# A change to a kernel

A Trainium2 kernel in Tile. Each change is traced through the code before it is run; then its result is given, and at the end why.

## The inputs

From the reference program:

~~~python
D_MODEL = 1024
BATCH = 1
SEQ = 512
DEPTH = 2
GRID_W = 64
CTX_LEN = 256
FNET_GROUPS = 4
FNET_GROUP_DIM = 128
FNET_WIDTH = FNET_GROUPS * FNET_GROUP_DIM
NA_HEADS = 8
NA_HEAD_DIM = 64
NA_WIDTH = NA_HEADS * NA_HEAD_DIM
NA_KH = 8
NA_KW = 16
NA_SCALE = NA_HEAD_DIM ** -0.5
MLA_HEADS = 8
MLA_Q_LORA = 256
MLA_KV_LORA = 128
MLA_NOPE_DIM = 64
MLA_ROPE_DIM = 32
MLA_V_DIM = 64
MLA_WIDTH = MLA_HEADS * MLA_V_DIM
MLA_SCALE = (MLA_NOPE_DIM + MLA_ROPE_DIM) ** -0.5
ATTN_BLOCK = 128
ROPE_BASE = 10000.0
N_BRANCH = 3
BRANCH_DIM = 512
FFN_HIDDEN = -(-8 * D_MODEL // (3 * 256)) * 256
NORM_EPS = 1e-5
DEEPNORM_ALPHA = (2 * DEPTH) ** 0.25
DEEPNORM_BETA = (8 * DEPTH) ** -0.25
IN_SIZES = (FNET_WIDTH, NA_WIDTH, NA_WIDTH, NA_WIDTH, MLA_Q_LORA, MLA_KV_LORA, MLA_ROPE_DIM, N_BRANCH * D_MODEL)
IN_DIM = int(sum(IN_SIZES))
IN_OFFSETS = [int(v) for v in np.cumsum(IN_SIZES)[:-1]]
DEPTH_2 = 1
HEAD_DIM = 64
BLOCK = 128
SWA_Q_HEADS = 8
SWA_KV_HEADS = 2
WINDOW = 128
def setup_inputs(seed=0):
    out = dict(first_inputs(seed))
    for name, value in second_inputs(seed + 1).items():
        if name != "x":
            out[name + "_2"] = value
    return out
def setup_inputs(seed=0):
    import zlib
    import numpy as np
    out = dict(_drawn_inputs(seed))
    spreads = {}
    factors = {'mla_q_norm_g': 8.0,
     'mla_kv_norm_g': 8.0,
     'w_qr': 3.197,
     'na_rpb': 8.0,
     'lru_ba_2': 27.328,
     'lru_bx_2': 6.132,
     'b_router_group_2': 4.522,
     'b_router_expert_2': 8.0}
    for name, (base, spread) in spreads.items():
        noise = np.random.default_rng([zlib.crc32(name.encode()), seed]).standard_normal(out[name].shape)
        drawn = base * np.exp(spread * noise) if base else spread * noise
        out[name] = jnp.asarray(drawn.astype(out[name].dtype))
    for name, factor in factors.items():
        out[name] = (out[name] * factor).astype(out[name].dtype)
    return out
~~~

## The kernel

This version passes the check below. Parts that the changes do not touch are left out, as marked.

~~~python
from contextlib import contextmanager
import numpy as np
import concourse.bass as bass
import concourse.tile as tile
from concourse import mybir
from concourse._compat import with_exitstack
F32 = mybir.dt.float32
F16 = mybir.dt.float16
BF16 = mybir.dt.bfloat16
I32 = mybir.dt.int32
U32 = mybir.dt.uint32
AF = mybir.ActivationFunctionType
# ... lines 13 to 15 left out
D = 1024
KD = 8
NL = 512
NCX = 256
# ... lines 20 to 26 left out
HI, LO = 0, 1
WS = 64.0
AS = 8.0
# ... lines 30 to 33 left out
CW = 64.0
# ... lines 35 to 48 left out
class Net:
    def __init__(self, ctx, tc, I, out):
        self.ctx, self.tc, self.nc, self.I, self.out = ctx, tc, tc.nc, I, out
# ... lines 52 to 54 left out
        self.xp = ent(tc.tile_pool(name="xp", bufs=1))
        self.sm = ent(tc.tile_pool(name="sm", bufs=2))
        self.wst = ent(tc.tile_pool(name="wst", bufs=4))
        self.w16 = ent(tc.tile_pool(name="w16", bufs=8))
        self.wmod = ent(tc.tile_pool(name="wmod", bufs=2))
# ... lines 60 to 63 left out
    def open_x(self):
        self.xpool = self.tc.tile_pool(name="xres", bufs=1, side="right", reuse_waits="tile")
        xp = self.xpool.__enter__()
# ... lines 67 to 82 left out
        nc, cp, I = self.nc, self.cp, self.I
# ... lines 84 to 100 left out
    def split(self, w, src, n, pool=False):
        nc = self.nc
        nc.scalar.activation(w[:, HI], src, AF.Copy, scale=WS)
        if pool:
            nc.gpsimd.tensor_scalar(src, src, WS, 0.0, op0=ALU.mult, op1=ALU.add)
            nc.gpsimd.tensor_tensor(w[:, LO], src, w[:, HI], op=ALU.subtract)
            return
        nc.vector.scalar_tensor_tensor(w[:, LO], src, WS, w[:, HI], ALU.mult, ALU.subtract)
    def load_w(self, ap, nk, ncol, dest=None):
        n = nk * ncol
        assert n <= 1056
        st = self.wst.tile([128, 1056], F32, tag="wst", name="wst")
        self.nc.sync.dma_start(st[:, :n].rearrange("p (k c) -> p k c", k=nk), ap)
        if dest is None:
            w = self.w16.tile([128, 2, 1056], F16, tag="w16", name="w16")
            self.split(w[:, :, :n], st[:, :n], n)
            return w[:, :, :n].rearrange("p t (k c) -> p t k c", k=nk)
        self.nc.scalar.activation(dest[:, HI], st[:, :n].rearrange("p (k c) -> p k c", k=nk), AF.Copy, scale=WS)
        self.nc.vector.scalar_tensor_tensor(dest[:, LO], st[:, :n].rearrange("p (k c) -> p k c", k=nk), WS,
                                            dest[:, HI], ALU.mult, ALU.subtract)
        return dest
    def mm3(self, outs, lhs, rhs, first=True, last=True):
        mm = self.nc.tensor.matmul
        n = len(lhs)
        for k in range(n):
            s, e = first and k == 0, last and k == n - 1
            for j, o in enumerate(outs):
                mm(o, lhs[k][HI], rhs[j][k][HI], start=s, stop=False)
            for j, o in enumerate(outs):
                mm(o, lhs[k][HI], rhs[j][k][LO], start=False, stop=False)
            for j, o in enumerate(outs):
                self.last_mm = mm(o, lhs[k][LO], rhs[j][k][HI], start=False, stop=e)
    def hilo(self, dst, src, scale):
        nc = self.nc
        nc.scalar.activation(dst[0], src, AF.Copy, scale=scale)
        nc.vector.scalar_tensor_tensor(dst[1], src, scale, dst[0], ALU.mult, ALU.subtract)
# ... lines 137 to 218 left out
        st = fetch(0)
# ... lines 220 to 252 left out
    def mod_cols(self, row, g, cols, bias, mod):
        nc = self.nc
        pt = self.one()
# ... lines 256 to 298 left out
        nc, I = self.nc, self.I
# ... lines 300 to 326 left out
    def ln_pool(self, name):
        with self.tc.tile_pool(name=name, bufs=2, reuse_waits="tile") as self.lp:
# ... lines 329 to 331 left out
        ps = self.one()
# ... lines 333 to 342 left out
        st = self.lp.tile([128, 512], F32, tag="row", name="lnst", bufs=1)
# ... lines 344 to 347 left out
    def ln_chunk(self, x, t0, n, apply, between=None):
# ... lines 349 to 356 left out
        more = ()
        for r, op in ((mu[:, :n], ALU.subtract), (rs, ALU.mult)):
            for k in range(0, KD, 2):
                xs = x[:, k:k + 2, t0:t0 + n]
                nc.vector.tensor_tensor(xs, xs, r[:, None, :].to_broadcast([128, 2, n]), op=op)
            if between and op == ALU.subtract:
                more = (between(x, t0, n, rs),)
        apply(x, t0, n, *more)
    def mod_apply(self, x, t0, n, a, G, B, m, al, save=True, share=False):
# ... lines 366 to 380 left out
        def residual():
            for kt in range(KD):
                xs = x[:, kt, t0:t0 + n]
# ... lines 384 to 393 left out
    def new_a(self):
        self.aL = self.xp.tile([128, 2, KD, NL], F16, tag="aL", name="aL")
        self.aC = self.xp.tile([128, 2, KD, NCX], F16, tag="aC", name="aC")
    def run(self):
        I, v, tc = self.I, self.v, self.tc
# ... lines 399 to 406 left out
        with tc.tile_pool(name="lnin", bufs=2) as lp:
            with tc.tile_pool(name="wmod0", bufs=8) as self.wmod:
# ... lines 409 to 423 left out
        for l in range(DEPTH):
# ... lines 425 to 427 left out
            if not self.last:
# ... lines 429 to 431 left out
                pool = tc.tile_pool(name="ln20", bufs=2, side="right", reuse_waits="tile")
                self.lp = pool.__enter__()
                with tc.tile_pool(name="mvs", bufs=1, side="right", reuse_waits="tile") as self.mv:
# ... lines 435 to 457 left out
    def spans(self, ps, ctx=None, rows=slice(0, 128)):
# ... lines 459 to 462 left out
    def mixer(self, mod):
        nc, tc, I, l, v = self.nc, self.tc, self.I, self.l, self.v
        T = NL if self.last else NT
        self.T = T
        with tc.tile_pool(name=f"mix{l}", bufs=1, reuse_waits="tile") as mp:
# ... lines 468 to 471 left out
            with tc.tile_pool(name=f"fn{l}", bufs=1, reuse_waits="tile") as fp:
                self.fnet(fp, yf)
            with tc.tile_pool(name=f"na{l}", bufs=2, reuse_waits="tile") as ap:
# ... lines 475 to 486 left out
            with tc.tile_pool(name=f"mq{l}", bufs=1, reuse_waits="tile") as qp:
                lat = self.mla_latents(qp)
                with tc.tile_pool(name=f"ml{l}", bufs=2, reuse_waits="tile") as ap:
# ... lines 490 to 504 left out
            with tc.tile_pool(name=f"so{l}", bufs=1, reuse_waits="tile") as op, self.ln_pool(f"ln1{l}"):
# ... lines 506 to 509 left out
                wx = op.tile([128, 4, 2, KD, 128], F16, name="wo")
                wo = [self.load_w(I["w_out"][l, :, 128 * b:128 * b + 128].rearrange("(k p) c -> p k c", p=128), KD, 128,
                                  wx[:, b - 4] if b >= 4 else None) for b in range(KD)]
                self.held = []
                for x, a, t0, n, m, y0 in self.chunks():
                    rhs = [[(self.pair(k)[:, HI, y0:y0 + n], self.pair(k)[:, LO, y0:y0 + n]) for k in range(KD)]]
                    for k0 in (0, 4):
                        ps = self.big()
                        for q in range(4):
                            w = wo[k0 + q]
                            self.mm3([ps[:, 256 * q:256 * q + 256]], [(w[:, HI, k], w[:, LO, k]) for k in range(KD)],
# ... lines 521 to 528 left out
    def branch(self, b, yT, blk, split=False):
        nc, I, l, T = self.nc, self.I, self.l, self.T
        ys = [yT[:, :, :, 0:NL]] + ([] if self.last else [yT[:, :, :, NL:NT]])
        st = {}
        def gate(m):
            kt = 2 * blk + m
            if m == 0:
                st["w"] = self.load_w(I["w_branch"][l, b, :, 256 * blk:256 * blk + 256].rearrange(
                    "(k p) c -> p k c", p=128), 4, 256)
            wg = self.load_w(self.w_cols(2464 + 1024 * b + 128 * kt, 128), KD, 128)
# ... lines 539 to 542 left out
        def proj(m):
# ... lines 544 to 552 left out
            if split:
                s = self.pair(kt)
                self.hilo((s[:, 0], s[:, 1]), self.acc[:, kt + 1], 0.5 * AS * INV)
# ... lines 556 to 559 left out
    def spread(self, fills, work, n0, n1):
        n = n1 - n0
        for i, f in enumerate(work):
            fills.setdefault(n0 + i * n // len(work), []).append(f)
# ... lines 564 to 576 left out
    def fnet(self, fp, yT):
        nc, I, T = self.nc, self.I, self.T
        ctx = not self.last
        W = T + (2 if ctx else 1)
# ... lines 581 to 589 left out
        for g in range(4):
            w = self.load_w(self.w_cols(128 * g, 128), KD, 128)
# ... lines 592 to 594 left out
            nc.scalar.activation(f, ps[:, :T], AF.Copy, scale=1.0 / WS)
            z = fp.tile([128, W], F32, tag="fz32", name="fz32", bufs=2)
# ... lines 597 to 607 left out
            h = fp.tile([128, 2, W], F16, tag="fz", name="fz", bufs=4)
            self.hilo((h[:, 0], h[:, 1]), z, 1.0)
            fz.append(h)
        if self.late:
            self.late[0]()
        for g in range(4):
            h = fz[g]
            ps = self.big()
            for i in range(T // 128):
                odd = (i // 2 if i < 4 else i) % 2
                c, k = slice(128 * i, 128 * i + 128), slice(128 * odd, 128 * odd + 128)
                self.mm3([ps[:, c]], [(h[:, HI, c], h[:, LO, c])], [[(cd[:, HI, k], cd[:, LO, k])]])
            self.mm3([ps[:, T:W]], [(cd[:, HI, 0:128], cd[:, LO, 0:128])], [[(h[:, HI, T:W], h[:, LO, T:W])]])
            pt = fp.tile([128, 2, T], F16, tag="fp", name="fp", bufs=2)
            self.hilo((pt[:, 0], pt[:, 1]), ps[:, :T], 1.0 / CS)
# ... lines 623 to 628 left out
            for j, (t0, m, mat) in enumerate(((0, 2, cn), (512, 1, cc)) if ctx else ((0, 2, cn),)):
                nk = 128 * m + 1
                py = self.one()
                for o, c in ((0, slice(0, nk)), (128 * m, slice(nk, 256 * m))):
                    q = [slice(t0 + o + 128 * i, t0 + o + 128 * i + 128) for i in range(m)]
                    self.mm3([py[:, c]], [(pt[:, HI, k], pt[:, LO, k]) for k in q],
# ... lines 635 to 643 left out
                if m == 2:
                    parts = ((0, 252, slice(8, 260), slice(511, 259, -1)), (252, 3, slice(1, 4), slice(7, 4, -1)))
                    nc.vector.tensor_copy(y[:, 0:5:4], cp[:, 255:257])
                else:
                    parts = ((0, 127, slice(513, 640), slice(767, 640, -1)),)
# ... lines 649 to 652 left out
            self.hilo((yT[:, 0, g], yT[:, 1, g]), y, 1.0)
# ... lines 654 to 656 left out
    def turn_rows(self, pool, P, nh, ntile):
        nc = self.nc
        n = nh * ntile * 128
        p16 = pool.tile([128, 2, n], F16, tag="p16", name="p16", bufs=2)
# ... lines 661 to 663 left out
        hi, lo = (p16[:, t].rearrange(pat, **kw) for t in (HI, LO))
        nc.scalar.activation(hi, P, AF.Copy)
        nc.vector.tensor_tensor(lo, P, hi, op=ALU.subtract)
        for t in (HI, LO):
            nc.sync.dma_start_transpose(out=ph[:, t].rearrange("p (b q) -> p b q", q=128), in_=p16[:, t])
        return ph
    def times_v(self, ph, nh, ntile, vs, O):
        for h in range(nh):
            lhs, rhs = [], []
            for j in range(ntile):
                o = 128 * (ntile * h + j)
                lhs.append((ph[:, HI, o:o + 128], ph[:, LO, o:o + 128]))
                rhs.append(vs(h, j))
            self.mm3([O(h)], lhs, [rhs])
# ... lines 678 to 685 left out
    def finish_pair(self, O, y, dst):
        self.nc.tensor.transpose(O[:, 256:384], y.rearrange("p h d -> p (h d)"), self.ident)
        self.hilo(dst, O[:, 256:384], 1.0)
    def project_v(self, vt, w, tiles, ncol):
        ps = self.big()
        i0, ni = tiles[0], len(tiles)
        for i in tiles:
            a, c = (self.aL, 128 * i) if i < 4 else (self.aC, 128 * (i - 4))
            lhs = [(a[:, HI, k, c:c + 128], a[:, LO, k, c:c + 128]) for k in range(KD)]
            rhs = [(w[:, HI, k], w[:, LO, k]) for k in range(KD)]
            self.mm3([ps[:, 256 * (i - i0):256 * (i - i0) + ncol]], lhs, [rhs])
        src = ps.rearrange("p (i c) -> p i c", c=256)[:, :ni, :ncol]
        self.hilo((vt[:, 0, i0:i0 + ni], vt[:, 1, i0:i0 + ni]), src, 1.0 / WS)
    def na_prep(self, ap, pr, out):
        nc, I, l, T = self.nc, self.I, self.l, self.T
        SC = 0.125 / (AS * AS)
        c0 = 128 * pr
        st = {}
        def make_q():
            wq = self.load_w(self.w_cols(512 + c0, 128), KD, 128)
# ... lines 706 to 708 left out
            self.hilo((q[:, 0], q[:, 1]), ps[:, :T], 1.0 / WS)
        def make_k():
            wk = self.load_w(self.w_cols(1024 + c0, 128), KD, 128)
# ... lines 712 to 714 left out
            self.hilo((k[:, 0], k[:, 1]), ps[:, :NT], 1.0 / WS)
        def make_v(part):
            if part == 0:
                st["wv"] = self.load_w(self.w_cols(1536 + c0, 128), KD, 128)
# ... lines 719 to 731 left out
    def na(self, ap, yT, pr, pre):
        SC = 0.125 / (AS * AS)
        out = [self.na_unit(ap, pre, pr, i, (yT[:, 0, pr, 128 * i:128 * i + 128], yT[:, 1, pr, 128 * i:128 * i + 128]),
                            SC) for i in range(4)]
        if not self.last:
            for i in range(2):
                t = NL + 128 * i
                out.append(self.ctx_unit(ap, pre, pr, i, (yT[:, 0, pr, t:t + 128], yT[:, 1, pr, t:t + 128]), SC))
        return out
    def na_unit(self, ap, pre, pr, i, dst, SC):
# ... lines 742 to 746 left out
        tq = slice(128 * i, 128 * i + 128)
        for h in range(2):
            r = slice(64 * h, 64 * h + 64)
            lhs = [(q[r, HI, tq], q[r, LO, tq])]
            for o, c in ((0, m0), (256, NL)):
                self.mm3([Sv[:, h, o:o + 256]], lhs, [[(k[r, HI, c:c + 256], k[r, LO, c:c + 256])]])
# ... lines 753 to 767 left out
        def vs(h, j):
            c = slice(64 * h, 64 * h + 64)
# ... lines 770 to 787 left out
    def ctx_unit(self, ap, pre, pr, i, dst, SC):
# ... lines 789 to 795 left out
        tq = slice(NL + 128 * i, NL + 128 * i + 128)
        for h in range(2):
            qh, kh = qk[h]
            self.mm3([Sv[:, h]], [(qh[:, HI, tq], qh[:, LO, tq])], [[(kh[:, HI, NL:NT], kh[:, LO, NL:NT])]])
# ... lines 800 to 805 left out
        def vs(h, j):
            c = slice(64 * h, 64 * h + 64)
# ... lines 808 to 813 left out
    def mla_latents(self, qp):
        nc, tc, I, l, T = self.nc, self.tc, self.I, self.l, self.T
# ... lines 816 to 821 left out
        pool = tc.tile_pool(name=f"mlp{l}", bufs=1, reuse_waits="tile")
        pp = pool.__enter__()
        def normed(ps_list, nt, dst, g):
            pm = self.big()
            raw = []
            for j, ps in enumerate(ps_list):
# ... lines 828 to 835 left out
                raw.append(c)
# ... lines 837 to 839 left out
            for j, c in enumerate(raw):
                nc.vector.scalar_tensor_tensor(c[:, :nt], c[:, :nt], g[:, j:j + 1], rs, ALU.mult, ALU.mult)
                self.hilo((dst[:, 0, j], dst[:, 1, j]), c[:, :nt], 1.0)
        ps_q = []
        for m in range(2):
            w = self.load_w(self.w_cols(2048 + 128 * m, 128), KD, 128)
            ps = self.big()
            self.dense(w, self.acts(), range(KD), None, 0, outs=self.spans(ps))
            ps_q.append(ps)
        normed(ps_q, T, cqn, gq)
        w = self.load_w(self.w_cols(2304, 128), KD, 128)
        ps = self.big()
        self.dense(w, self.acts(True), range(KD), None, 0, outs=self.spans(ps, True))
        normed([ps], NT, ckn, gkv)
        w = self.load_w(I["w_kr"][l].rearrange("(k p) c -> p k c", p=128), KD, 64)
        ps = self.big()
        lhs = [(w[:, HI, k], w[:, LO, k]) for k in range(KD)]
        rhs = [[(a[:, HI, k], a[:, LO, k]) for k in range(KD)] for a in self.acts(True)]
        self.mm3(self.spans(ps, True, slice(0, 64)), lhs, rhs)
# ... lines 859 to 861 left out
        self.hilo((krn[:, 0], krn[:, 1]), kr, 1.0)
        pool.__exit__(None, None, None)
        return cqn, ckn, krn
    def mla_prep(self, ap, pr, out, cqn, ckn, krn):
        nc, I, l, T = self.nc, self.I, self.l, self.T
        st = {}
        def make_kv():
            wkv = self.load_w(I["w_ukv"][l, pr][:, None], 1, 256)
            pk = self.big()
            self.mm3(self.spans(pk, True), [(wkv[:, HI, 0, 0:128], wkv[:, LO, 0, 0:128])],
                     [[(ckn[:, HI, 0, 0:NL], ckn[:, LO, 0, 0:NL])], [(ckn[:, HI, 0, NL:], ckn[:, LO, 0, NL:])]])
            st["k"] = []
            for h in range(2):
                kh = ap.tile([96, 2, NT], F16, tag="kh", name="kh", bufs=4)
                self.hilo((kh[0:64, 0], kh[0:64, 1]), pk[64 * h:64 * h + 64, :NT], 1.0 / WS)
                nc.gpsimd.dma_start(kh[64:96], krn)
                st["k"].append(kh)
            vt = st["v"] = ap.tile([128, 2, 6, 128], F16, tag="vm", name="vm")
            pv = self.big()
            for i in range(6):
                t = slice(128 * i, 128 * i + 128)
                self.mm3([pv[:, t]], [(ckn[:, HI, 0, t], ckn[:, LO, 0, t])],
                         [[(wkv[:, HI, 0, 128:256], wkv[:, LO, 0, 128:256])]])
            self.hilo((vt[:, 0], vt[:, 1]), pv[:, :NT].rearrange("p (i c) -> p i c", c=128), AS / WS)
        def make_q(h):
            if h == 0:
                st["w"] = self.load_w(I["w_q"][l, :, 256 * pr:256 * pr + 256].rearrange("(k p) c -> p k c", p=128), 2,
# ... lines 889 to 895 left out
            nc.scalar.activation(q32[0:64], pq[0:64, :NL], AF.Copy, scale=1.0 / WS)
            self.rope(q32[64:96], pq[64:96, :NL], pq[96:128, :NL], 64, 1.0 / WS)
            self.hilo((qh[:, 0, :NL], qh[:, 1, :NL]), q32, 1.0)
            if not self.last:
                self.hilo((qh[:, 0, NL:], qh[:, 1, NL:]), pq[0:96, NL:NT], 1.0 / WS)
            st["q"].append(qh)
# ... lines 902 to 904 left out
    def mla(self, ap, yT, pr, pre):
# ... lines 906 to 911 left out
        if not self.last:
            for i in range(2):
                t = NL + 128 * i
                out.append(self.ctx_unit(ap, pre, pr, i, (yT[:, 0, pr, t:t + 128], yT[:, 1, pr, t:t + 128]), SC))
        return out
    def rope(self, dst, x, xs, p0, scale):
        nc = self.nc
        nc.vector.tensor_tensor(xs, xs, self.ctab[p0 + 32:p0 + 64], op=ALU.mult)
        nc.vector.scalar_tensor_tensor(dst, x, scale, self.ctab[p0:p0 + 32], ALU.mult, ALU.mult)
        nc.vector.scalar_tensor_tensor(dst, xs, scale, dst, ALU.mult, ALU.add)
    def mla_head(self, ap, pre, pr, i, h, sh, dst, SC):
# ... lines 923 to 926 left out
        tq = slice(128 * i, 128 * i + 128)
        qh, kh = qk[h]
        S = self.big()
        self.mm3([S[:, 0:NL], S[:, NL:NT]], [(qh[:, HI, tq], qh[:, LO, tq])],
# ... lines 931 to 939 left out
        c = slice(64 * h, 64 * h + 64)
# ... lines 941 to 945 left out
    def ffn(self, S2, mod):
        nc, tc, I, l, T, v = self.nc, self.tc, self.I, self.l, self.T, self.v
        parts = (8, 8, 6)
        K1, KL = sum(parts[:-1]), parts[-1]
        with tc.tile_pool(name=f"ff{l}", bufs=1, reuse_waits="tile") as fp:
            hs = []
            wr = fp.tile([128, 2, KL, D], F16, name="wr")
            segs = [slice(0, NL)] + ([] if self.last else [slice(NL, NT)])
            for blk in range(KF):
                c = slice(128 * blk, 128 * blk + 128)
                wg = self.load_w(I["w_ffn_gate"][l, :, c].rearrange("(k p) c -> p k c", p=128), KD, 128)
                pg = self.big()
                wu = self.load_w(I["w_ffn_up"][l, :, c].rearrange("(k p) c -> p k c", p=128), KD, 128)
# ... lines 959 to 971 left out
                nc.vector.scalar_tensor_tensor(t, t, 0.5 * AS * INV * INV, pu[:, :T], ALU.mult, ALU.mult)
                h = fp.tile([128, 2, T], F16, tag="h", name="h", bufs=10)
                nc.scalar.copy(h[:, 0], t)
                nc.vector.tensor_tensor(h[:, 1], t, h[:, 0], op=ALU.subtract)
                hs.append(h)
# ... lines 977 to 979 left out
                if blk + 1 in (parts[0], K1):
                    k0 = 0 if blk + 1 == parts[0] else parts[0]
                    kn = blk + 1 - k0
                    for kt in range(KD):
                        w = self.load_w(I["w_ffn_down"][l, 128 * k0:128 * (k0 + kn), 128 * kt:128 * kt + 128].rearrange(
# ... lines 985 to 988 left out
                        self.mm3(self.spans(ps), lhs, rhs)
# ... lines 990 to 998 left out
            for b in range(KL):
                k = K1 + b
                self.load_w(I["w_ffn_down"][l, 128 * k:128 * k + 128, None, :], 1, D, wr[:, :, b:b + 1])
            for x, a, t0, n, m, y0 in self.chunks():
                for hh in range(2):
                    ps = self.big()
                    for q in range(4):
                        kt = 4 * hh + q
                        c = slice(128 * kt, 128 * kt + 128)
                        lhs = [(wr[:, HI, k, c], wr[:, LO, k, c]) for k in range(KF - K1)]
                        rhs = [(hs[K1 + k][:, HI, y0:y0 + n], hs[K1 + k][:, LO, y0:y0 + n]) for k in range(KF - K1)]
                        self.mm3([ps[:, 256 * q:256 * q + 256]], lhs, [rhs])
# ... lines 1011 to 1039 left out
        ps = self.one()
# ... lines 1041 to 1043 left out
    def natural(self, x, t0, n, v):
# ... lines 1045 to 1056 left out
        for kt in range(KD):
# ... lines 1058 to 1061 left out
            nc.scalar.copy(hi, cols(t))
            nc.vector.tensor_tensor(lo, cols(t), hi, op=ALU.subtract)
    def mod2(self):
        nc, I = self.nc, self.I
        cp = self.bp2 = self.ctx.enter_context(self.tc.tile_pool(name="b2", bufs=1, reuse_waits="tile"))
        self.rows = {g: cp.tile([128, 512], F32, name=f"mrow{g}") for g in (1, 2)}
        self.rd = self.tc.dram_tile([4, D], F32, name="mod_rows")
        self.modB = cp.tile([128, 48, 1], F32, name="mod2")
        self.bg = self.modvec_sums(I["w_mod_2"], (2,), self.v("b_mod2"), self.modB,
                                   lambda: [self.xp.tile([128, 2, 1024], F32, tag="aC", name="mv2")[:, 0]],
                                   keep=self.rows)
    def mod2_end(self):
        nc, tc, I, cp = self.nc, self.tc, self.I, self.bp2
        self.Am = self.affine("Am", self.v("norm_mix"), None, self.modB, 0, 1, 1)
        self.hd = tc.dram_tile([NL, D], F32, name="h_rows")
        self.yd = tc.dram_tile([2 * NL, D], F32, name="y_rows")
# ... lines 1078 to 1081 left out
    def router_consts(self):
        nc, I, cp = self.nc, self.I, self.bp2
        st = cp.tile([128, KD, 20], F32, name="rst")
# ... lines 1085 to 1087 left out
        ps = self.one()
# ... lines 1089 to 1094 left out
        nc.vector.tensor_tensor(st, st, G.to_broadcast([128, KD, 20]), op=ALU.mult)
        self.wr = cp.tile([128, 2, KD, 20], F16, name="wr")
        self.split(self.wr, st, KD * 20)
# ... lines 1098 to 1105 left out
    def mod_rows(self):
        nc, I = self.nc, self.I
        b = self.sm.tile([128, 512], F32, tag="mrow", name="bmrow", bufs=1)
        for g in (1, 2):
# ... lines 1110 to 1113 left out
            if g == 1:
                nc.vector.tensor_scalar(h, h, INV, None, op0=ALU.mult)
                nc.vector.tensor_scalar(r[64:128], r[64:128], AS, None, op0=ALU.mult)
            else:
                nc.gpsimd.dma_start(b, I["bmod_rows"][2])
                nc.vector.tensor_scalar(h, h, 1.0, AS, op0=ALU.add, op1=ALU.mult)
# ... lines 1120 to 1123 left out
    def bcast_rows(self, lp, tp):
        nc, I = self.nc, self.I
        bc = []
        for i in range(4):
            t = self.wmod.tile([128, D], F32, tag="wmod", name="brow") if i < 2 else \
                (tp, lp)[i - 2].tile([128, D], F32, name=f"brow{i}", bufs=1)
            nc.sync.dma_start(t, self.rd[i].partition_broadcast(128))
            bc.append(t)
        self.nfin = lp.tile([128, D], F32, name="nfin")
# ... lines 1133 to 1154 left out
        return u
    def second(self):
        nc, tc, I, cp = self.nc, self.tc, self.I, self.cp
        with tc.tile_pool(name="sb", bufs=1, reuse_waits="tile") as bp:
            with tc.tile_pool(name="lru", bufs=1, side="right", reuse_waits="tile") as rp:
                yT = self.hybrid(bp, rp, self.a2)
        with tc.tile_pool(name="fin", bufs=1, reuse_waits="tile") as lp:
            self.moe(lp, yT)
    def out_proj(self, lp, op, yT):
        nc = self.nc
        xn = self.xn = lp.tile([128, 4, D], F32, name="xn")
        self.bcast_rows(lp, op)
        wo = [self.load_w(self.I["w_out_2"][128 * k:128 * k + 128, None, :], 1, D)[:, :, 0] for k in range(KD)]
        aT = self.aT = self.xp.tile([128, 2, KD, NL], F16, tag="aL", name="a3")
        def project(i, parts):
            c = slice(128 * i, 128 * i + 128)
            ps = self.big()
            for js in parts:
                self.mm3([ps[:, j:j + 512] for j in js], [(yT[:, HI, k, c], yT[:, LO, k, c]) for k in range(KD)],
                         [[(w[:, HI, j:j + 512], w[:, LO, j:j + 512]) for w in wo] for j in js])
            return ps
        ss = op.tile([128, 4, 2], F32, name="oss")
        ms = op.tile([128, 4], F32, name="oms")
        self.rl = lp.tile([128, 4], F32, name="orl")
        ps0 = project(0, ((0, 512),))
        for i in range(4):
# ... lines 1181 to 1183 left out
            (nc.vector.tensor_copy if i % 2 else nc.scalar.copy)(xn[:, i], ps)
        ps = ps0
        for i in range(4):
            c = slice(128 * i, 128 * i + 128)
            nxt = project(i + 1, ((0, 512),) if i < 2 else ((0,), (512,))) if i < 3 else None
            t = op.tile([128, D], F32, tag="ot", name="ot")
            pt = self.big()
            for h in range(2):
                f = slice(512 * h, 512 * h + 512)
                ks = slice(4 * h, 4 * h + 4)
                nc.vector.tensor_tensor(t[:, f], ps[:, f], self.gm[:, f], op=ALU.mult)
                nc.vector.tensor_tensor(xn[:, i, f], xn[:, i, f], t[:, f], op=ALU.add)
                for k in range(4 * h, 4 * h + 4):
                    nc.tensor.transpose(pt[:, 128 * k:128 * k + 128], xn[:, i, 128 * k:128 * k + 128], self.ident)
                self.hilo((aT[:, 0, ks, c], aT[:, 1, ks, c]), pt[:, f].rearrange("p (k t) -> p k t", k=4), AS)
# ... lines 1199 to 1202 left out
            r = slice(0 if i == 1 else i, i + 1)
            n = r.stop - r.start
            nc.vector.tensor_tensor(ms[:, r], ss[:, r, 0], ss[:, r, 1], op=ALU.add)
            nc.vector.tensor_scalar(ms[:, r], ms[:, r], 1.0 / D, EPS2, op0=ALU.mult, op1=ALU.add)
            rs = self.rsqrt(ms[:, r], [128, n], op, f"osr{i}")
            nc.vector.tensor_scalar(self.rl[:, r], rs, INV, None, op0=ALU.mult)
            for m in range(n):
                j = r.start + m
                h = op.tile([128, D], F32, tag="oh", name="oh")
# ... lines 1212 to 1233 left out
    def hybrid(self, bp, rp, a):
        nc, tc, I = self.nc, self.tc, self.I
        w2 = I["w_in_2"]
        def wload(c0, n):
            return self.load_w(w2[:, c0:c0 + n].rearrange("(k p) c -> p k c", p=128), KD, n)
        def pair(c0, n=2, early=False):
            ps = self.big()
            ws = [wload(c0 + 128 * m, 128) for m in range(n)]
            for c in (slice(0, 32), slice(32, 64)) if early else (slice(0, 64),):
                for m, w in enumerate(ws):
                    t = lambda x: x.rearrange("p (r c) -> p r c", r=8)[:, :, c] if early else x
                    self.mm3([t(ps[:, 512 * m:512 * m + 512])], [(w[:, HI, k], w[:, LO, k]) for k in range(KD)],
                             [[(t(a[:, HI, k]), t(a[:, LO, k])) for k in range(KD)]])
            return ps
        def tokens(c0, widths):
            ps = self.big()
            o = 0
            for n in widths:
                w = wload(c0 + o, n)
                for i in range(4):
                    c = slice(128 * i, 128 * i + 128)
                    self.mm3([ps[:, 256 * i + o:256 * i + o + n]], [(a[:, HI, k, c], a[:, LO, k, c]) for k in range(KD)],
# ... lines 1256 to 1258 left out
        qA = self.xp.tile([128, 2, 4, 512], F16, tag="aC", name="qA")
# ... lines 1260 to 1270 left out
        nc.vector.tensor_scalar(og, self.v("out_gain"), AS, None, op0=ALU.mult)
        def queries(b, **k):
            ps = pair(256 * b, **k)
            self.hilo((qA[:, 0, 2 * b:2 * b + 2], qA[:, 1, 2 * b:2 * b + 2]), ps.rearrange("p (m t) -> p m t", m=2),
                      1.0 / WS)
        nc.vector.memset(xb, 0.0)
        ps = pair(640, early=True)
        nc.scalar.activation(xb[:, :, 3:515], ps.rearrange("p (m t) -> p m t", m=2), AF.Copy, scale=INV)
        ps = pair(896, early=True)
# ... lines 1280 to 1286 left out
        self.hilo((vA[:, 0], vA[:, 1]), tok[:, :, 0:128], 1.0 / WS)
# ... lines 1288 to 1295 left out
        ps = pair(512, 1)
        self.hilo((kA[:, 0], kA[:, 1]), ps[:, :512], 1.0 / WS)
        def two(c0, t):
            ps = pair(c0)
            self.hilo((t[:, 0], t[:, 1]), ps.rearrange("p (m t) -> p m t", m=2), 1.0 / WS)
        def values():
            tok = tokens(1664, (128, 128))
            self.hilo((vC[:, 0], vC[:, 1]), tok, 1.0 / WS)
        with tc.tile_pool(name="att", bufs=2, reuse_waits="tile") as ap:
            self.nph = HH
            units = self.swa(ap, qA, kA, vA, yA, ss)
            prep, more = self.fox(ap, qC, kC, vC, lf, yC, ss)
# ... lines 1308 to 1310 left out
            for u in range(3, 14):
                fills.setdefault(u, []).append(step)
            for u in range(13, 13 + 6):
                fills.setdefault(u, []).append(lambda: next(heads(), None))
            heads = lambda: out.get("heads") or out.setdefault("heads", self.normed_heads(bp, yA, ss[:, 0:4], out["yT"], 0, og))
            self.pipeline(units + more, fills, DH)
# ... lines 1317 to 1323 left out
    def rg_lru(self, rp, xb, gb, out, og):
        nc, I, v = self.nc, self.I, self.v
        cw, cb = v("conv_w"), v("conv_b")
        half = lambda: self.wmod.tile([128, 1024], F32, tag="wmod", name="half").rearrange("p (m t) -> p m t", m=2)
        xc = half()
# ... lines 1329 to 1335 left out
        self.hilo((xh[:, 0], xh[:, 1]), xc, AS)
        wl = self.load_w(I["w_lru"], 4, 128)
# ... lines 1338 to 1342 left out
        for g in range(2):
            ps = self.big()
            t = rp.tile([128, 2, 512], F32, name=f"gate{g}")
            for m in range(2):
                o = ps[:, 512 * m:512 * m + 512]
                i = 2 * g + m
                self.mm3([o], [(wl[:, HI, i], wl[:, LO, i])], [[(xh[:, HI, m], xh[:, LO, m])]])
                nc.scalar.activation(t[:, m], o, AF.Tanh, scale=0.5 * INV, bias=hb[:, i:i + 1])
            gates.append(t)
# ... lines 1352 to 1360 left out
        t2 = half()
# ... lines 1362 to 1399 left out
    def swa(self, ap, qA, kA, vA, yA, ss):
        nc, I = self.nc, self.I
        SC = 0.125 / (AS * AS)
# ... lines 1403 to 1408 left out
        def unit(n, j0):
            w = 256 if n else 128
            k0 = 128 * (n - 1) if n else 0
            q = slice(128 * n, 128 * n + 128)
# ... lines 1413 to 1415 left out
            for j in range(2):
                for h in range(2):
                    r = slice(64 * h, 64 * h + 64)
                    self.mm3([Sv[:, h, j, :w]], [(qA[r, HI, j0 + j, q], qA[r, LO, j0 + j, q])],
# ... lines 1420 to 1440 left out
            nc.vector.tensor_scalar(sums, sums, AS, None, op0=ALU.mult)
# ... lines 1442 to 1453 left out
    def fox(self, ap, qC, kC, vC, lf, yC, ss):
        nc, I = self.nc, self.I
        SC = 0.125 / (AS * AS)
# ... lines 1457 to 1463 left out
        st = {}
        def prep():
# ... lines 1466 to 1473 left out
            t = self.xp.tile([128, 7, 512], F32, tag="aL", name="ck")
# ... lines 1475 to 1487 left out
        def unit(n, ps):
            w = 128 * n + 128
            nh = 2 * len(ps)
            q = slice(128 * n, 128 * n + 128)
            S = self.big()
            Sv = S.rearrange("p (h c) -> p h c", h=2)
            for i, p in enumerate(ps):
                c = slice(w * i, w * i + w)
                for h in range(2):
                    r = slice(64 * h, 64 * h + 64)
                    self.mm3([Sv[:, h, c]], [(qC[r, HI, p, q], qC[r, LO, p, q])],
                             [[(kC[r, HI, p, :w], kC[r, LO, p, :w])]], last=False)
                    nc.tensor.matmul(Sv[:, h, w * i + w - 128:w * i + w], ib, mb, start=False, stop=True)
            for i, p in enumerate(ps):
                c = slice(w * i, w * i + w)
# ... lines 1503 to 1518 left out
            nc.vector.tensor_scalar(sums[:, :nh], sums[:, :nh], AS, None, op0=ALU.mult)
# ... lines 1520 to 1532 left out
    def router(self, mp, a):
        nc, I = self.nc, self.I
# ... lines 1535 to 1539 left out
        ps = self.one()
        pv = ps[:, :128].rearrange("p (i c) -> p i c", c=32)[:, :, :20]
        for i in range(4):
            c = slice(128 * i, 128 * i + 128)
            self.mm3([pv[:, i]], [(a[:, HI, k, c], a[:, LO, k, c]) for k in range(KD)],
# ... lines 1545 to 1577 left out
    def router_weights(self, mp, pad, top, o1, w, spread):
# ... lines 1579 to 1593 left out
        nc.vector.scalar_tensor_tensor(sm[:, 2], sm[:, 2], CW, sm[:, 0], ALU.mult, ALU.mult)
# ... lines 1595 to 1597 left out
        nc, I = self.nc, self.I
# ... lines 1599 to 1601 left out
        ps = self.one()
# ... lines 1603 to 1646 left out
    def slots(self, ep, items):
# ... lines 1648 to 1653 left out
                for i in range(4):
                    nc.tensor.matmul(ps[:, 2 * k:2 * k + 2], M[:, i], vals[:, i, c0:c0 + 2], start=i == 0, stop=i == 3)
            return ps[:, 0:2 * n].rearrange("p (k c) -> p k c", c=2)
        for place, _ in items:
            M = ep.tile([128, 4, 128], F16, tag="eM", name="eM", bufs=4)
            nc.vector.tensor_tensor(M, self.iotah[:, None, :].to_broadcast([128, 4, 128]),
                                    place[:, :, None].to_broadcast([128, 4, 128]), op=ALU.is_equal)
            Ms.append(M)
        ix = ep.tile([128, 4, 2], U32, tag="eix", name="eix", bufs=6)
        nc.vector.tensor_scalar(ix[:, :n], gather(0), OOB, None, op0=ALU.add)
# ... lines 1664 to 1670 stand in the diff
        ind = ep.tile([128, 4, 4, 16], F32, tag="eind", name="eind", bufs=1)
        nc.vector.tensor_scalar(ind[:, 0], self.xt, float(m), None, op0=ALU.is_equal)
        nc.vector.tensor_tensor(ind[:, 1], ind[:, 0], self.pl, op=ALU.mult)
        r = ep.tile([128, 4, 4], F32, tag="er", name="er", bufs=2)
        nc.vector.tensor_reduce(r[:, 0], ind[:, 1], AX.X, ALU.add)
        v = ep.tile([128, 4, 4], F32, tag="exv", name="exv", bufs=2)
        for c in range(4):
            nc.vector.tensor_tensor(ind[:, 1 + c % 3], ind[:, 0], self.vals[:, :, :, c], op=ALU.mult)
            nc.vector.tensor_reduce(v[:, :, c], ind[:, 1 + c % 3], AX.X, ALU.add)
        vals = ep.tile([128, 4, 4], F16, tag="exh", name="exh", bufs=2)
        nc.vector.tensor_copy(vals, v)
        place = ep.tile([128, 4], F16, tag="exp", name="exp", bufs=2)
        nc.vector.tensor_copy(place, r[:, 0])
        q = ep.tile([128, 3, 16], F32, tag="eq", name="eq", bufs=1)
# ... lines 1685 to 1687 left out
        e = ep.tile([128, 1], F32, tag="ee", name="ee", bufs=1)
        nc.vector.tensor_reduce(e, q[:, 2], AX.X, ALU.add)
        ei = ep.tile([128, 1], I32, tag="ei", name="ei", bufs=2)
        nc.vector.tensor_copy(ei, e)
        return place, vals, ei
    def load_expert(self, e, b, st):
        nc, I = self.nc, self.I
        if b == 4 or b == 5:
            nc.sync.dma_start(st, self.of_expert(I["w_down"], e, 128 * (b - 4), 128))
            return st
        v = st.rearrange("p (k g c) -> p k g c", k=2, g=2)
# ... lines 1699 to 1716 stand in the diff
        return w[bass.ds(e, 1), r0:r0 + n, :].rearrange("a k c -> (a k) c")
    def expert_no(self, ei):
        return self.nc.values_load(ei[0:1, 0:1], engines=(mybir.EngineType.SP,), min_val=0, max_val=15)
    def fetch(self, n, ix):
        hg = self.hg[n % 4]
        self.nc.gpsimd.indirect_dma_start(
            out=hg, out_offset=None, in_=self.hd, in_offset=bass.IndirectOffsetOnAxis(ap=ix[:, 0:1], axis=0),
            bounds_check=NL - 1, oob_is_err=False)
        return hg
    def turn(self, ep, hg):
        nc = self.nc
        hT = ep.tile([128, 2, KD, 128], F16, tag="ehT", name="ehT", bufs=2)
        pt = self.big()
        for k in range(KD):
            nc.tensor.transpose(pt[:, 128 * k:128 * k + 128], hg[:, 128 * k:128 * k + 128], self.ident)
        self.hilo((hT[:, 0], hT[:, 1]), pt.rearrange("p (k t) -> p k t", k=KD), 1.0)
        return hT
    def expert_up(self, ep, hT, W):
        nc = self.nc
        pg = self.one()
        self.mm3([pg], [(hT[:, HI, k], hT[:, LO, k]) for k in range(KD)],
                 [[(W[k // 2][:, HI, k % 2], W[k // 2][:, LO, k % 2]) for k in range(KD)]])
        t = ep.tile([128, 256], F32, tag="et", name="et", bufs=2)
        nc.scalar.activation(t, pg[:, 0:256], AF.Tanh, scale=0.5 * INV)
        nc.vector.scalar_tensor_tensor(t, t, 1.0, pg[:, 0:256], ALU.add, ALU.mult)
        nc.vector.scalar_tensor_tensor(t, t, 0.5 * AS * INV * INV, pg[:, 256:512], ALU.mult, ALU.mult)
        return t
    def expert_down(self, ep, t, W, ix, ws):
        nc = self.nc
# ... lines 1746 to 1757 stand in the diff
            out=self.yd, out_offset=bass.IndirectOffsetOnAxis(ap=ix[:, 1:2], axis=0), in_=y, in_offset=None,
            bounds_check=2 * NL - 1, oob_is_err=False)
        for o in self.scat:
            self.tc.declare_no_dep(st.ins, o.ins, reason="rows of other pairs")
        self.scat.append(st)
# ... lines 1763 to 1775 stand in the diff
            with tc.tile_pool(name="moe", bufs=1, reuse_waits="tile") as ep:
                self.experts(ep, xn, W0)
    def experts(self, ep, xn, W0):
        nc, tc = self.nc, self.tc
        hg = self.bp2.tile([128, 4, D], F32, tag="x2", name="hg")
        nc.gpsimd.memset(hg, 0.0)
        self.hg = [hg[:, i] for i in range(4)]
        self.ey = self.xp.tile([128, 2, D], F32, tag="aC", name="ey")
        self.scat = []
        steps = self.dispatch(ep)
        next(steps)
        N = 16 + NX
        ix, ws, W, T = {}, {}, {}, {}
        hT = {}
        rows = {}
        def prepare_slots(ns):
            items = []
            for n in ns:
                if n < 16:
                    items.append((self.V[:, :, n], self.vals[:, :, n]))
                else:
                    place, vals, rows[n] = self.extra(ep, n - 16)
                    items.append((place, vals))
            g = self.slots(ep, items)
            ix.update(zip(ns, next(g)))
            return lambda: ws.update(zip(ns, next(g)))
        more = [self.bp2.tile([128, 4, D], F32, tag="a", name="wsa"), self.xp.tile([128, 4, D], F32, tag="aL", name="wsb")]
        self.more = [t[:, k] for t in more for k in range(4)]
        hgs = {}
        more = []
        for ns in ((0,), (1, 2, 3)):
            more.append(prepare_slots(ns))
# ... lines 1808 to 1814 stand in the diff
        next(steps)
        for n in range(N):
            if (n + 2) % 4 == 0 and n + 2 < N:
                prepare_slots(range(n + 2, min(n + 6, N)))()
            if n + 2 < N:
                hgs[n + 2] = self.fetch(n + 2, ix[n + 2])
            if 0 < n < N - 1:
                hT[n + 1] = self.turn(ep, hgs[n + 1])
                W[n + 1] = self.expert_weights(n + 1, n + 1 if n + 1 < 16 else self.expert_no(rows[n + 1]))
            T[n] = self.expert_up(ep, hT[n], W[n])
            if n:
                self.expert_down(ep, T[n - 1], W[n - 1], ix[n - 1], ws[n - 1])
        self.expert_down(ep, T[N - 1], W[N - 1], ix[N - 1], ws[N - 1])
        extra = nc.values_load(self.nx[0:1, 0:1], min_val=0, max_val=7)
        with tc.If(extra > NX):
            for m in range(NX, 7):
                place, vals, row = self.extra(ep, m)
                (ixm,), (wsm,) = self.slots(ep, [(place, vals)])
                h = self.turn(ep, self.fetch(m, ixm))
                Wm = self.expert_weights(N + m, self.expert_no(row))
                self.expert_down(ep, self.expert_up(ep, h, Wm), Wm, ixm, wsm)
        self.fy = self.bp2.tile([128, 2, 2, D], F32, tag="a", name="fy")
        ss = ep.tile([128, 4], F32, name="fss")
# ... lines 1838 to 1844 left out
        for i in range(0, 4, 2):
            s = ss[:, i:i + 2]
            nc.vector.tensor_scalar(s, s, 1.0 / D, EPS2, op0=ALU.mult, op1=ALU.add)
            rs = self.rsqrt(s, [128, 2], ep, "fr")
# ... lines 1849 to 1860 left out
def _constants():
# ... lines 1862 to 1883 left out
    ab = np.where((dist >= 0) & (dist < 128), -slopes[:, None, None] * dist * (8.0 * AS * AS), NEG)
# ... lines 1885 to 1907 left out
def prepare(i):
# ... lines 1909 to 1946 left out
    qa = w[:, :512].reshape(D, 2, 4, 64).transpose(0, 2, 1, 3).reshape(D, 512)
    o["w_in_2"] = np.concatenate([qa, w[:, 512:640], w[:, 768:1024], w[:, 1024:1280], w[:, 1280:1536], w[:, 1536:1792],
                                  w[:, 1792:2048], w[:, 640:768], w[:, 2048:2052]], 1)
    o["w_mod_2"], o["w_out_2"] = f["w_mod_2"][0], f["w_out_2"][0]
# ... lines 1951 to 1960 left out
    for g, n in enumerate(("lru_wa_2", "lru_wx_2")):
        for b in range(8):
            r = slice(32 * (b % 4), 32 * (b % 4) + 32)
# ... lines 1964 to 1966 left out
def kernel(**inputs):
# ... lines 1968 to 1971 left out
    I = {k: nc.dram_tensor(f"in_{k}", a.shape, mybir.dt.from_np(a.dtype), kind="ExternalInput").ap()
         for k, a in arrays.items()}
    out = nc.dram_tensor("out_0", (NL, D), F32, kind="ExternalOutput").ap()
# ... lines 1975 to 1977 left out
    return r.results[0]["out_0"].reshape(1, NL, D)
~~~

## The check

Each version is built for the chip and then run in the instruction-level simulator with its race detector on. The run must end, and the outputs must be finite and agree with the reference within bounds. A version can fail by a data race, a semaphore race, a deadlock, NaN or inf, wrong values, a read of memory that it has not written, or a refusal by the build. The simulator fills memory that was never written with NaN and refuses most reads of bytes that still belong to an earlier tile. Tile gives a tile its slot at its first write; tiles of one tag take their slots in the order in which the code first writes them, while other ready work may be reordered; a deadlock over slots is found when the kernel is built. The race detector takes semaphore waits and drains, with what follows from them, as order. Queue order serves between TensorE's matmuls and transposes, except in the row-tile case below; on another engine it does not order a compute instruction's write after an earlier compute instruction's read, whatever the distance. It also counts as data races, when nothing orders them, two engines on one PSUM bank and 32-partition quadrant, reads included; two matmuls from different row tiles of one tiling mode into one bank and quadrant; and two Pool instructions in which different Q7 cores both read or both write the same 16 partitions, the cores being counted from each operand's start partition. A wait on an engine's compute instruction covers its earlier compute instructions. Most reads of SBUF or PSUM bytes last written under another tensor's name are refused, padding included.

## Change 1, to the kernel above

~~~diff
--- before.py
+++ after.py
@@ -1664,7 +1664,7 @@
         yield [ix[:, k] for k in range(n)]
         ws = ep.tile([128, 4], F32, tag="ews", name="ews", bufs=6)
         nc.vector.tensor_reduce(ws[:, :n], gather(2), AX.X, ALU.add)
-        nc.vector.tensor_scalar(ws[:, :n], ws[:, :n], 1.0 / (CW * AS * WS), None, op0=ALU.mult)
+        nc.vector.tensor_scalar(ws[:, :n], ws[:, :n], 1.0 / (CW * AS), None, op0=ALU.mult)
         yield [ws[:, k:k + 1] for k in range(n)]
     def extra(self, ep, m):
         nc = self.nc
@@ -1699,18 +1699,24 @@
         for g, n in enumerate(("w_gate", "w_up")):
             nc.sync.dma_start(v[:, :, g], self.of_expert(I[n], e, 256 * b, 256).rearrange("(k p) c -> p k c", p=128))
         return st
-    def split_expert(self, b, st, p16):
-        w = p16.tile([128, 2, 1056], F16, tag="w16", name="w16")[:, :, :1024]
-        self.split(w, st, 1024, b == 5)
-        return w.rearrange("p t (k c) -> p t k c", c=512 if b < 4 else 1024)
+    def split_expert(self, st):
+        w = self.w16.tile([128, 2, 1056], F16, tag="w16", name="w16")[:, :, :1024]
+        self.split(w, st, 1024)
+        return w.rearrange("p t (k c) -> p t k c", c=512)
+    def down_stage(self):
+        k = self.ndown % 6
+        self.ndown += 1
+        if k < 4:
+            return self.wdn.tile([128, 1024], F32, tag="wdn", name="wdn")
+        return self.more[k + 2]
     def expert_weights(self, n, e):
         out = []
-        for b in range(6 if n else 4):
-            k = self.nblk % 15 if n else 4
+        for b in range(4):
+            k = self.nblk % 13 if n else 4
             st = self.more[k - 7] if k > 6 else self.stage[k > 3].tile([128, 1056], F32, tag="wst", name="wst")[:, :1024]
             self.nblk += n > 0
-            out.append(self.split_expert(b, self.load_expert(e, b, st), self.half[n % 2 == 0 and b < 4]))
-        return out
+            out.append(self.split_expert(self.load_expert(e, b, st)))
+        return out + [self.load_expert(e, b, self.down_stage()) for b in (4, 5)]
     def of_expert(self, w, e, r0, n):
         if isinstance(e, int):
             return w[e, r0:r0 + n, :]
@@ -1746,12 +1752,12 @@
         pt = self.one()
         for k in range(2):
             nc.tensor.transpose(pt[:, 128 * k:128 * k + 128], t[:, 128 * k:128 * k + 128], self.ident)
-        h = ep.tile([128, 2, 2, 128], F16, tag="eh", name="eh", bufs=2)
-        self.hilo((h[:, 0], h[:, 1]), pt[:, 0:256].rearrange("p (k t) -> p k t", k=2), 1.0)
+        h = ep.tile([128, 2, 128], F32, tag="eh", name="eh", bufs=2)
+        nc.scalar.copy(h, pt[:, 0:256].rearrange("p (k t) -> p k t", k=2))
         ps = self.big()
-        self.mm3([ps[:, 0:512], ps[:, 512:1024]], [(h[:, HI, k], h[:, LO, k]) for k in range(2)],
-                 [[(W[4 + k][:, HI, 0, c], W[4 + k][:, LO, 0, c]) for k in range(2)]
-                  for c in (slice(0, 512), slice(512, 1024))])
+        for k in range(2):
+            for c in (slice(0, 512), slice(512, 1024)):
+                nc.tensor.matmul(ps[:, c], h[:, k], W[4 + k][:, c], start=k == 0, stop=k == 1)
         y = self.ey[:, len(self.scat) % 2]
         nc.vector.scalar_tensor_tensor(y, ps, ws, self.gf, ALU.mult, ALU.mult)
         st = nc.gpsimd.indirect_dma_start(
@@ -1763,13 +1769,10 @@
     def moe(self, lp, yT):
         nc, tc = self.nc, self.tc
         with tc.tile_pool(name="wxs", bufs=3, reuse_waits="tile") as xs, \
-                tc.tile_pool(name="wxh", bufs=4, reuse_waits="tile") as x16:
-            self.stage, self.half = (self.wst, xs), (self.w16, x16)
-            self.nblk = 0
+                tc.tile_pool(name="wdn", bufs=4, reuse_waits="tile") as self.wdn:
+            self.stage = (self.wst, xs)
+            self.nblk = self.ndown = 0
             W0 = self.expert_weights(0, 0)
-            st = self.xp.tile([128, 2, D], F32, tag="aC", name="wdown")
-            for k in range(2):
-                W0.append(self.load_expert(0, 4 + k, st[:, k]))
             with tc.tile_pool(name="op", bufs=2, reuse_waits="tile") as op:
                 self.out_proj(lp, op, yT)
             xn = self.xn
@@ -1808,7 +1811,7 @@
             n = ns[0]
             hgs[n] = self.fetch(n, ix[n])
             hT[n] = self.turn(ep, hgs[n])
-            W[n] = self.expert_weights(n, n) if n else W0[:4] + [self.split_expert(b, W0[b], self.w16) for b in (4, 5)]
+            W[n] = self.expert_weights(n, n) if n else W0
         next(steps)
         for f in more:
             f()
~~~

### Trace

1. The diff, in order.
 - `slots`: the weight factor changes from `1.0 / (CW * AS * WS)` to `1.0 / (CW * AS)`.
 - `split_expert`: always takes tag `w16` from `self.w16`, with no Pool branch.
 - `down_stage` (new): four slots of pool `wdn`, [128,1024] F32, plus `self.more[k + 2]` for k = 4, 5.
 - `expert_weights`: four split blocks, stage period 13 instead of 15, then two raw F32 w_down blocks.
 - `expert_down`: `h` becomes F32 [128,2,128], and mm3 becomes four F32 matmuls per call.
 - `moe`: pool `wxh` goes, pool `wdn` comes, and the `aC` tile "wdown" goes.
 - `experts`: `W[0] = W0`.

2. Scale. Is dropping WS right? In `expert_up`, t carries AS: `0.5 * AS * INV * INV` on the gate and up products, and `hT` carries the scale of the h rows. Before, W[4+k] was split with `scale=WS`, so ps = AS·WS·y. Now W is raw, so ps = AS·y. The factor `1/(CW*AS)` times CW held in the weights gives y. Every `expert_down` caller, the `tc.If` branch included, gets raw W from `expert_weights`, so the scale agrees everywhere.

3. F16 range of ws. `ws` is F32 and stays so. `h` F32 matches W F32, so no operand dtypes are mixed. A [128,128] stationary, 512 moving columns and a 512-column F32 output fill one bank each: ps[:,0:512] and ps[:,512:1024] are separate banks.

4. Accumulation. The order is k=0 c0 start, k=0 c1 start, k=1 c0 stop, k=1 c1 stop. Each start clears only its own bank, so the groups do not clear each other. Contraction: h[:, k] is [hidden 128, token 128], and W[4+k] is rows 128k..128k+127 of w_down by 1024 columns. The result is token by D, as before.

5. The write of h. `nc.scalar.copy(h, pt...)` reads PSUM F32 and writes SBUF F32, shapes [128,2,128] on both sides. Legal for ScalarE. `tag="eh"` has one shape only: 2·2·128·2 = 1024 bytes before, 2·128·4 = 1024 bytes now.

6. `load_expert` for b = 4, 5: `nc.sync.dma_start(st, self.of_expert(I["w_down"], e, 128*(b-4), 128))`, then `return st`. The destination is [128,1024]; the source rows [128,1024]. For k<4 st is a tile, for k≥4 a view `self.more[6]` or `self.more[7]`. The b==4/5 test precedes the rearrange, so the raw shape is fine. `expert_no` loads its value for SP alone, and the DMA is on SP.

7. Is `self.more` present when needed? W0 is built before `experts`: n=0, `ndown` 0 then 1, so k = 0, 1 and `wdn` is used. `self.more` is set before `prepare_slots`. Expert 1 takes ndown 2, 3: wdn. Expert 2 takes 4, 5: more[6], more[7]. Expert 3 takes 6, 7: k = 0, 1.

8. Do stage uses overlap more[6], more[7]? `self.nblk % 13` gives k from 0 to 12, so `self.more[k - 7]` spans more[0]..more[5]. `down_stage` takes more[6], more[7]. These are disjoint, and 6 + 2 = 8 fills the list exactly. more[7] is the last slice of the `aL` tile "wsb"; in the previous code k up to 14 reached it too.

9. Stage slots. k in 0..3 gives `self.stage[False]` = wst (bufs 4, 1056 columns), and k in 4..6 gives xs (bufs 3). For n = 0, k = 4 for all four blocks: `xs`, 3 slots, the fourth waits on the split of the first. That split follows directly in program order, so it frees.

10. Slot lifetime in w16, bufs=8. W0 holds four slots from `w16` through `out_proj`. Before, `self.half[n % 2 == 0 and b < 4]` put n = 0 in x16. In `out_proj`, `wo = [self.load_w(...) for k in range(KD)]` takes `w16` eight times, and all eight are live at once: `project` uses `for w in wo` for every i. Does the eighth ever get a slot?

11. Counting by hand. First writes: W0 blocks b = 0..3 take w16 slots 1..4. Then wo[0..3] take slots 5..8. wo[4] needs a slot freed by a W0 block. W0's last reader is `expert_up(ep, hT[0], W[0])`, in `experts`, after `hT[0] = turn(hgs[0])`, which reads rows fetched from `self.hd`.

12. What feeds `self.hd`? Its rows are made in `out_proj` from `xn`, which adds `ps` from `project`. `project(0, ((0, 512),))` reads all of wo[0..7]. So expert_up(0) waits for out_proj, which waits for wo[4], which waits for a slot held by W0, which waits for expert_up(0). The wait is circular. Could the tile scheduler give wo its slots first? Tiles of one tag are first written in code order, and W0's writes come first in `moe`. The pool is the same `self.w16` with tag `w16` in both places, `ent(tc.tile_pool(name="w16", bufs=8))`, and `load_w` with `dest=None` takes it.

13. Is there any other pool for `wo`? `load_w` writes `w = self.w16.tile([128, 2, 1056], F16, tag="w16", ...)` without a choice, and nothing printed rebinds `self.w16`. `moe` formerly set only `self.stage`, `self.half` and `self.nblk`. Inside `out_proj` the comprehension keeps `[:, :, 0]` views, which stay in use in `project(1..3)`. Demand is 4 + 8 = 12 against 8.

14. Remaining places. The steady state afterwards needs W[n] and W[n+1], 8 slots: when W[n+1] is made in trip n, `expert_up(n)` follows in code and W[n-1]'s F16 blocks were last read by `expert_up(n-1)`, so 8 suffice. `wdn` rotates in sixes: at trip n, W[n+1] takes ndown 2n+2, 2n+3, while W[n-1] and W[n] are live, six in all. With four tile slots, the reused pair belongs to the expert three back, or after its `expert_down`, so it is free.

15. Space. `wxh` held 4·4224 = 16896 bytes per partition; `wdn` holds 4·4096 = 16384. The footprint falls.

16. Weighing. Scale, shapes, PSUM groups and the new staging close. The one open fault is the w16 slot cycle, set by code order and independent of schedule: W0's four blocks are held across an eight-block `wo`. It should be met when the kernel is built, before any value is computed. The forecast is a deadlock over slots.

Verdict before the run: it deadlocks (chance of passing: 4 in 100).

### Result

The version deadlocked.

~~~text
DeadlockException: Deadlock detected!
Tile wsa_25400 (needed by I-25613, InstDMACopy from kernel.py::1700) is waiting for a slot of tag 'a' of pool 'b2' (bufs=1); all of that tag's slots are held by y2T_24086.
Tile w16_24832 (needed by I-24833, InstActivation from kernel.py::103) is waiting for a slot of tag 'w16' (without tag= or offset=, a tile's tag is its name) of pool 'w16' (bufs=8); all of that tag's slots are held by w16_24771, w16_24777, w16_24783, w16_24789, w16_24812, w16_24817, w16_24822, w16_24827.
Tile wst_25462 (needed by I-25463, InstDMACopy from kernel.py::1700) is waiting for a slot of tag 'wst' (without tag= or offset=, a tile's tag is its name) of pool 'wst' (bufs=4); all of that tag's slots are held by wst_24830, wst_24835, wst_24840, wst_24845.
Tile wdn_25745 (needed by I-25746, InstDMACopy from kernel.py::1696) is waiting for a slot of tag 'wdn' (without tag= or offset=, a tile's tag is its name) of pool 'wdn' (bufs=4); all of that tag's slots are held by wdn_24792, wdn_24794, wdn_25486, wdn_25488.
Tile wst_25898 (needed by I-25899, InstDMACopy from kernel.py::1700) is waiting for a slot of tag 'wst' (without tag= or offset=, a tile's tag is its name) of pool 'wxs' (bufs=3); all of that tag's slots are held by wst_25595, wst_25601, wst_25607.
If the tiles on a line above must be live at the same time, raise bufs= for their tag or give some of them another tag.
  line 1978, in kernel: with tile.TileContext(nc) as tc:
~~~

## Trying a fix

Steps 10 to 12 found it. `w16_24771` to `w16_24789` are W0, `w16_24812` to `w16_24827` are `wo[0..3]`, and `w16_24832` is `wo[4]`. The `wsa`, `wst` and `wdn` lines follow from it. W0 needs four other slots; `wdn` has them once W0's raw w_down blocks return to `aC`.

~~~diff
--- before.py
+++ after.py
@@ -1700,6 +1700,9 @@
             nc.sync.dma_start(v[:, :, g], self.of_expert(I[n], e, 256 * b, 256).rearrange("(k p) c -> p k c", p=128))
         return st
-    def split_expert(self, st):
-        w = self.w16.tile([128, 2, 1056], F16, tag="w16", name="w16")[:, :, :1024]
+    def split_expert(self, st, n):
+        if n:
+            w = self.w16.tile([128, 2, 1056], F16, tag="w16", name="w16")[:, :, :1024]
+        else:
+            w = self.wdn.tile([128, 2, 1024], F16, tag="wdn", name="w0h")
         self.split(w, st, 1024)
         return w.rearrange("p t (k c) -> p t k c", c=512)
@@ -1716,6 +1719,7 @@
             st = self.more[k - 7] if k > 6 else self.stage[k > 3].tile([128, 1056], F32, tag="wst", name="wst")[:, :1024]
             self.nblk += n > 0
-            out.append(self.split_expert(self.load_expert(e, b, st)))
-        return out + [self.load_expert(e, b, self.down_stage()) for b in (4, 5)]
+            out.append(self.split_expert(self.load_expert(e, b, st), n))
+        down = None if n else self.xp.tile([128, 2, D], F32, tag="aC", name="wdown")
+        return out + [self.load_expert(e, b, self.down_stage() if n else down[:, b - 4]) for b in (4, 5)]
     def of_expert(self, w, e, r0, n):
         if isinstance(e, int):
~~~

All eight `w16` slots are free for `wo`. The F16 blocks of W0 take 4096 bytes each, exactly a `wdn` slot, so space does not grow. Later w_down tiles wait for `expert_up(0)`, which needs none of them. `ey` takes `aC` at its first write, after the matmuls of `expert_down(0)` read "wdown". The residual risk is a fault the deadlock hid, in the F32 matmuls or the new rotation; the left-out lines could also matter. Chance of passing: 84 in 100.

The patched version passed the check.

The run confirms that the slot cycle is gone and that the F32 matmuls and the rotation hold in the check; the patched version was not run on a chip. The patch cures the fault. It brings back the "wdown" tile in `aC`, which the change had removed. While W0 fills all four `wdn` slots, each w_down block of experts 1 and 2 cannot load before `expert_up(0)` has read the W0 block whose slot it takes.

## Why change 1 failed

The deciding rule comes from the stated check: a tile takes its slot at its first write, and tiles of one tag are first written in code order. W0's four blocks therefore come before the eight `wo` blocks in `w16`, whatever the schedule. Before the change, `self.half[n % 2 == 0 and b < 4]` put W0 in `x16`, which left all eight slots to `wo`.

On a chip. The build stops while the instructions are being ordered, so no program exists and nothing reaches a chip.

The trace in hindsight. The forecast was right. Steps 11 and 12 decided it, and the eight holders in the message match their count.

Step 13 rested on nothing in the left-out lines rebinding `self.w16`; the message settles that. Step 2 rested on `INV` and the scale of the h rows, which are not printed. The patched version keeps that scale, the F32 matmuls and the six-way down rotation, which now starts at expert 1, and it passed. For the failing version itself, no values were computed.

To carry over. When a change moves long-lived tiles from their own pool into a shared tag, add them to every other set of that tag that must be live together after their first write and before their last reader can run, and compare with `bufs`. Here 4 prefetched expert blocks met 8 `wo` blocks in 8 slots.
